# A change to a kernel

A Trainium2 kernel in Tile for eight cores. Each change is traced through the code before it is run; then its result is given, and at the end why.

## The inputs

From the reference program:

~~~python
D_MODEL = 1024
BATCH = 1
SEQ = 1024
DEPTH = 2
GRID_W = 64
CTX_LEN = 256
EPS = 1e-6
DN_HEADS = 4
DN_DK = 128
DN_DV = 128
DN_CHUNK = 64
DN_CONV_W = 3
QK_W = DN_HEADS * DN_DK
V_W = DN_HEADS * DN_DV
QKV_W = 2 * QK_W + V_W
POOL_WINDOWS = (2, 4, 8, 16)
POOL_GROUP = D_MODEL // 8
POOL_WIDTH = len(POOL_WINDOWS) * POOL_GROUP
MIX_WIDTH = V_W + POOL_WIDTH
EVEN_IN = QKV_W + V_W + 4 * DN_HEADS + POOL_WIDTH
SC_CONV_W = 3
N_EXPERTS = 16
D_EXPERT = D_MODEL // 2
EC_CAPACITY_FACTOR = 2
N_EVEN = (DEPTH + 1) // 2
N_ODD = DEPTH // 2
kernel_name = "hybrid_dit_deltanet_pool_shortconv_ecmoe"
_drawn_inputs = setup_float32
def setup_float32(seed: int = 0) -> dict:
    key = jax.random.key(0)
    ks = jax.random.split(key, 24)
    f32 = jnp.float32
    D = D_MODEL
    nrm = lambda k, shape, s: jax.random.normal(k, shape, f32) * s
    dt = jnp.exp(jax.random.uniform(ks[10], (N_EVEN, 2, DN_HEADS), f32, math.log(1e-3), math.log(1e-1)))
    return {
        "x": nrm(ks[0], (BATCH, SEQ, D), 1.0),
        "c": nrm(ks[1], (BATCH, D), 1.0),
        "ctx": nrm(ks[2], (BATCH, CTX_LEN, D), 1.0),
        "c_ctx": nrm(ks[3], (D,), 1.0),
        "ada_w": nrm(ks[4], (DEPTH, D, 6 * D), 0.5 * D ** -0.5),
        "ada_b": nrm(ks[5], (DEPTH, 6 * D), 0.02),
        "norm_mix": 1.0 + nrm(ks[6], (DEPTH, D), 0.02),
        "norm_ffn": 1.0 + nrm(ks[7], (DEPTH, D), 0.02),
        "norm_final": 1.0 + nrm(ks[8], (D,), 0.02),
        "ev_w_in": nrm(ks[9], (N_EVEN, D, EVEN_IN), D ** -0.5),
        "dn_conv": nrm(ks[11], (N_EVEN, DN_CONV_W, QKV_W), DN_CONV_W ** -0.5),
        "dn_a_log": jnp.log(jax.random.uniform(ks[12], (N_EVEN, 2, DN_HEADS), f32, 1.0, 16.0)),
        "dn_dt_bias": dt + jnp.log(-jnp.expm1(-dt)),
        "dn_norm": 1.0 + nrm(ks[13], (N_EVEN, DN_DV), 0.02),
        "pool_w": nrm(ks[14], (N_EVEN, len(POOL_WINDOWS), POOL_GROUP, POOL_GROUP), POOL_GROUP ** -0.5),
        "pool_scale": 1.0 + nrm(ks[15], (N_EVEN, POOL_WIDTH), 0.1),
        "ev_w_out": nrm(ks[16], (N_EVEN, MIX_WIDTH, D), MIX_WIDTH ** -0.5),
        "sc_w_in": nrm(ks[17], (N_ODD, D, 3 * D), D ** -0.5),
        "sc_conv": nrm(ks[18], (N_ODD, SC_CONV_W, D), SC_CONV_W ** -0.5),
        "sc_w_out": nrm(ks[19], (N_ODD, D, D), D ** -0.5),
        "router": nrm(ks[20], (DEPTH, D, N_EXPERTS), D ** -0.5),
        "w_gate": nrm(ks[21], (DEPTH, N_EXPERTS, D, D_EXPERT), D ** -0.5),
        "w_up": nrm(ks[22], (DEPTH, N_EXPERTS, D, D_EXPERT), D ** -0.5),
        "w_down": nrm(ks[23], (DEPTH, N_EXPERTS, D_EXPERT, D), D_EXPERT ** -0.5),
    }
def setup_float32(seed=0):
    import zlib
    import numpy as np
    out = dict(_drawn_inputs(seed))
    spreads = {}
    factors = {'ctx': 6.469,
     'c_ctx': 8.0,
     'norm_mix': 3.894,
     'norm_ffn': 6.113,
     'norm_final': 3.005,
     'dn_norm': 8.0}
    for name, (base, spread) in spreads.items():
        noise = np.random.default_rng([zlib.crc32(name.encode()), seed]).standard_normal(out[name].shape)
        drawn = base * np.exp(spread * noise) if base else spread * noise
        out[name] = __import__('jax').numpy.asarray(drawn.astype(out[name].dtype))
    for name, factor in factors.items():
        out[name] = (out[name] * factor).astype(out[name].dtype)
    return out
def setup_inputs():
    return {k: jnp.asarray(v).astype(jnp.bfloat16) for k, v in setup_float32(0).items()}
~~~

## The kernel

This version passes the check below. Parts that the changes do not touch are left out, as marked.

~~~python
from contextlib import ExitStack
import numpy as np
import concourse.bass as bass
from concourse import mybir
F32 = mybir.dt.float32
BF = mybir.dt.bfloat16
F16 = mybir.dt.float16
AF = mybir.ActivationFunctionType
ALU = mybir.AluOpType
AX = mybir.AxisListType
RG = [list(range(8))]
EPS = 1e-6
# ... lines 13 to 24 left out
def dbg(tc, name, ap):
    pass
def _consts():
    n = np.arange(128)
    eye = np.eye(128, dtype=np.float32)
    rev = eye[::-1].copy()
    triu = (n[:, None] <= n[None, :]).astype(np.float32)
    striu = (n[:, None] < n[None, :]).astype(np.float32)
    masks = []
# ... lines 34 to 39 left out
    for w in (2, 4, 8, 16):
# ... lines 41 to 43 left out
        a = np.zeros((64, 64), np.float32)
        for i in range(64):
            a[i, lo[i]:hi[i]] = 1.0 / (hi[i] - lo[i])
        a = a - np.eye(64, dtype=np.float32)
        f = np.zeros((128, 128), np.float32)
        f[:64, :64] = a.T
        f[64:, 64:] = a.T
        pools.append(f)
    return eye, rev, triu, striu, masks, pools
def kernel(tc, ins, outs):
    import ml_dtypes
    nc = tc.nc
# ... lines 56 to 62 stand in the diff
    pid = Y.partition_id()
    dr = pid % 2
    hd = pid // 2
    pid_v = V.partition_id()
    dr_v = pid_v % 2
    def gather(dst, src, pat, kind="repeat"):
        with tc.collective(replica_groups=RG, shared_outs=[dst], sems=1) as cc:
            inc = cc.remote_dma_broadcast_einops(dst, src, remote_sem=cc.sems[0], **{kind: pat})
            cc.wait_inc(cc.sems[0], inc, acquire=[dst])
    def after(a, b):
        tc.add_manual_dep(a.ins, b.ins.name, mybir.DependencyInfo(mybir.DependencyClass.NoSync, mybir.DependencyReason.DATA), reason="order")
    es = ExitStack()
    pp = es.enter_context(tc.sbuf_pool(name="pp", bufs=1))
    psp = es.enter_context(tc.psum_pool(name="ps", bufs=8))
    def ps(dt=F32, n=512):
        return psp.tile([128, n], dt, name="ps", tag="ps")
    pe = es.enter_context(tc.sbuf_pool(name="pe", bufs=1))
    es_mix = ExitStack()
    mp = es_mix.enter_context(tc.sbuf_pool(name="mix", bufs=1))
    es_cv = ExitStack()
    cv = es_cv.enter_context(tc.sbuf_pool(name="cv", bufs=1))
    es_pj = ExitStack()
    pj = es_pj.enter_context(tc.sbuf_pool(name="pj", bufs=1))
# ... lines 86 to 94 stand in the diff
    G.dma_start(out=rowsA[96:112, :], in_=ins["norm_mix"].rearrange("l (r p) -> (l r) p", p=128))
    G.dma_start(out=rowsA[112:128, :], in_=ins["norm_ffn"].rearrange("l (r p) -> (l r) p", p=128))
    wq = pj.tile([128, 8, 386], BF, name="wq")
    wi = ins["ev_w_in"][0].rearrange("(k p) c -> p k c", p=128)
    wg16 = pj.tile([128, 8, 16], BF, name="wg16")
    Y.dma_start(out=wg16[:], in_=wi[:, :, 2048:2064])
    perm = pp.tile([128, 128], BF, name="perm")
    Y.dma_start(out=perm[:], in_=c_perm[bass.ds(dr, 1), :, :].rearrange("o p c -> (o p) c"))
    xts = []
    def loadx(c):
        if c < 2:
            b = c + dr * (1 - 2 * c)
            src = ins["ctx"][0, bass.ds(b * 128, 128), :]
        else:
            b = (c - 2) + dr * (7 - 2 * (c - 2))
            src = ins["x"][0, bass.ds(b * 128, 128), :]
        xtc = pj.tile([128, 1024], BF, name="xt", tag="xt", bufs=10)
        xts.append(xtc)
        Y.dma_start(out=xtc[:], in_=src)
# ... lines 114 to 116 left out
        Y.dma_start(out=wq[:, :, 128 * b:128 * b + 128], in_=wi[:, :, bass.ds(hd * 128 + 512 * b, 128)])
# ... lines 118 to 124 left out
    G.dma_start(out=rowsB[9:33, :], in_=ins["sc_conv"][0].rearrange("t (r p) -> (t r) p", p=128))
    G.dma_start(out=rowsB[33:37, :], in_=ins["pool_scale"][0].rearrange("(r p) -> r p", p=128))
    G.dma_start(out=rowsB[37:38, :], in_=ins["dn_norm"][:, :])
    ab = pp.tile([128, 2], BF, name="ab")
    G.dma_start(out=ab[:, 0:1], in_=ins["dn_a_log"][:, 0, :].partition_broadcast(128).rearrange("p a b -> p (a b)"))
    G.dma_start(out=ab[:, 1:2], in_=ins["dn_dt_bias"][:, 0, :].partition_broadcast(128).rearrange("p a b -> p (a b)"))
    for c in range(3, 10):
        loadx(c)
    xown = mp.tile([128, 1024], BF, name="xown")
    Y.dma_start(out=xown[:], in_=ins["x"][0, bass.ds(pid * 128, 128), :])
# ... lines 135 to 140 stand in the diff
    ident16 = pp.tile([128, 128], F16, name="ident16")
    G.tensor_copy(ident16[:], identb)
    rev16 = pp.tile([128, 128], F16, name="rev16")
    G.tensor_copy(rev16[:], cst[:, 384:512])
    triuf = pp.tile([128, 128], F32, name="triuf")
    G.tensor_copy(triuf[:], cst[:, 128:256])
    permf = pp.tile([128, 128], F32, name="permf")
    G.tensor_copy(permf[:], perm[:])
    onesb = pp.tile([128, 128], BF, name="onesb")
    V.memset(onesb[:], 1.0)
    ones16 = pp.tile([128, 128], F16, name="ones16")
    V.memset(ones16[:], 1.0)
    onesf = pp.tile([128, 128], F32, name="onesf")
    V.memset(onesf[:], 1.0)
    nhalf = pp.tile([128, 16], F32, name="nhalf")
# ... lines 156 to 163 stand in the diff
        n = src.shape[1]
        t = pp.tile([128, 16], F32, name="rsqt", tag="rsqt", bufs=4)
        V.tensor_scalar(t[:, 0:n], src, scale, EPS, op0=ALU.mult, op1=ALU.add)
        G.tensor_tensor(out=dst, in0=t[:, 0:n], in1=nhalf[:, 0:n], op=ALU.pow)
    ccf = pp.tile([128, 2], F32, name="ccf")
    V.tensor_copy(ccf[:], cc2[:])
    cs = pp.tile([128, 2], F32, name="cs")
    S.activation(cs[:], ccf[:], AF.Exp, scale=-1.0)
    V.tensor_scalar(cs[:], cs[:], 1.0, None, op0=ALU.add)
    V.reciprocal(cs[:], cs[:])
# ... lines 174 to 191 left out
    colA = pp.tile([128, 128], F32, name="colA")
# ... lines 193 to 198 left out
    colB = pp.tile([128, 38], F32, name="colB")
    V.tensor_copy(colB[:], pB[:, 0:38])
    def AB(sc, sh, nrm, nm):
        a = pp.tile([128, 8], F32, name=nm + "a")
        V.scalar_tensor_tensor(a[:], sc, 1.0, nrm, op0=ALU.add, op1=ALU.mult)
        return a, sh
    A1x, B1x = AB(mdA[:, 8:16, 0], mdA[:, 0:8, 0], colA[:, 96:104], "m1x")
    A1c, B1c = AB(mdA[:, 8:16, 1], mdA[:, 0:8, 1], colA[:, 96:104], "m1c")
    def rowform(col, nm, ev=None):
        r = pp.tile([128, 1024], F32, name="row" + nm, tag="row" + nm, bufs=1)
        for q in range(2):
            p = ps()
            for k in range(4):
# ... lines 212 to 217 stand in the diff
    QH = mp.tile([128, 1280], F16, name="QH")
    KH = mp.tile([128, 1280], F16, name="KH")
    VH = mp.tile([128, 1280], F16, name="VH")
    rstdx = mp.tile([128, 10], F32, name="rstdx")
    gatec = mp.tile([128, 10, 2], F32, name="gatec")
    gi = dr_v * 4 + pid_v // 2
    V.tensor_copy(wq[:, :, 384:385], wg16[:, :, bass.ds(gi, 1)])
    V.tensor_copy(wq[:, :, 385:386], wg16[:, :, bass.ds(gi + 8, 1)])
    wx = pj.tile([128, 8, 386], F16, name="wx")
    wc = pj.tile([128, 8, 386], F16, name="wc")
# ... lines 228 to 235 left out
    xT = pj.tile([128, 8, 1280], BF, name="xT")
    ssx = pj.tile([128, 10], F32, name="ssx")
    rb = pj.tile([128, 1280], F32, name="rb")
    def xtile(c):
        jk = pj.tile([128, 1024], BF, name="jk", tag="jk", bufs=2)
# ... lines 241 to 244 left out
        V.tensor_copy(xT[:, :, 128 * c:128 * c + 128], p[:].rearrange("p (k t) -> p k t", k=8))
    def rstds(c0, n):
        rsq(rstdx[:, c0:c0 + n], ssx[:, c0:c0 + n], 1.0 / 1024)
        p = ps()
        for c in range(n):
# ... lines 250 to 267 stand in the diff
    for c in range(2, 6):
        xtile(c)
    rstds(2, 4)
    project(0)
    for c in range(6, 10):
# ... lines 273 to 278 stand in the diff
        for k in range(8):
            T.matmul(pb[:, 4 * b:4 * b + 4], lhsT=wq[:, k, 128 * b:128 * b + 128], rhs=bh[:, k, :], start=(k == 0), stop=(k == 7))
    bs4 = pj.tile([128, 3, 4], F32, name="bs4")
    V.tensor_copy(bs4[:], pb[:, 0:12].rearrange("p (a b) -> p a b", b=4))
    bsum = pj.tile([128, 3, 2], F32, name="bsum")
    V.tensor_add(bsum[:], bs4[:, :, 0:2], bs4[:, :, 2:4])
    bneg = pj.tile([128, 3, 2], F32, name="bneg")
    V.tensor_scalar(bneg[:], bsum[:], -1.0, None, op0=ALU.mult)
# ... lines 287 to 290 left out
    gb4 = pj.tile([128, 4, 2], F32, name="gb4")
    V.tensor_copy(gb4[:], pg[:, 0:8].rearrange("p (a b) -> p a b", b=2))
    gbi = pj.tile([128, 2, 2], F32, name="gbi")
    V.tensor_add(gbi[:], gb4[:, 0:2, :], gb4[:, 2:4, :])
    bcv = cv.tile([128, 3, 2], F32, name="bcv")
    wsum = pj.tile([128, 3], F32, name="wsum")
    V.tensor_add(wsum[:], colB[:, 0:3], colB[:, 3:6])
    V.tensor_add(wsum[:], wsum[:], colB[:, 6:9])
    V.tensor_mul(bcv[:], bsum[:], wsum[:].unsqueeze(2).broadcast_to([128, 3, 2]))
    dg = cv.tile([128, 9, 128], F16, name="dg")
    for i in range(9):
# ... lines 302 to 315 stand in the diff
    dbg(tc, "gatec", gatec[:])
    sm = lambda nm: mp.tile([128, 10], F32, name=nm)
    beta, ld, tA, tB = sm("beta"), sm("ld"), sm("tA"), sm("tB")
    S.activation(beta[:], gatec[:, :, 0], AF.Exp, scale=-1.0)
    abf = mp.tile([128, 2], F32, name="abf")
    V.tensor_copy(abf[:], ab[:])
    ea = mp.tile([128, 1], F32, name="ea")
    S.activation(ea[:], abf[:, 0:1], AF.Exp)
    V.tensor_scalar(tA[:], gatec[:, :, 1], abf[:, 1:2], None, op0=ALU.add)
    V.tensor_scalar(tB[:], tA[:], -1.0, None, op0=ALU.mult)
    V.tensor_tensor(out=tB[:], in0=tA[:], in1=tB[:], op=ALU.min)
# ... lines 327 to 333 stand in the diff
    ada_part(adaw1, 0, 48, adB[:, 32:80].unsqueeze(2), 1)
    adBr = pj.tile([128, 8, 80], F32, name="adBr")
    gather(adBr[:], adB[:], "R p f -> S p R f")
    mdB = pp.tile([128, 80], F32, name="mdB")
    V.tensor_reduce(mdB[:], adBr[:].rearrange("p r f -> p f r"), axis=AX.X, op=ALU.add)
    V.tensor_add(mdB[:], mdB[:], colA[:, 16:96])
# ... lines 340 to 387 stand in the diff
    S.activation(jk[:], xown[:], AF.Square, accum_out=sso[:])
    rso = pj.tile([128, 1], F32, name="rso")
    rsq(rso[:], sso[:], 1.0 / 1024)
    for k in range(8):
        T.transpose(po[:, 128 * k:128 * k + 128], xown[:, 128 * k:128 * k + 128], identb)
    prb = ps()
    T.matmul(prb[:, 0:128], lhsT=rso[:].broadcast_to([128, 128]), rhs=identf[:], start=True, stop=True)
    rob = pj.tile([128, 128], F32, name="rob")
    V.tensor_copy(rob[:], prb[:, 0:128])
    ho = pj.tile([128, 8, 128], F32, name="ho")
    V.tensor_mul(ho[:], po[:].rearrange("p (k t) -> p k t", k=8), rob[:].unsqueeze(1).broadcast_to([128, 8, 128]))
# ... lines 399 to 406 left out
    plr = pj.tile([128, 512], F16, name="plr")
    S.copy(plr[:], pl[:])
    plmr = pj.tile([128, 4, 128], F16, name="plmr")
    G.tensor_copy(plmr[:], plm[:])
    pgm = ps()
    for g in range(4):
        T.matmul(pgm[:, 128 * g:128 * g + 128], lhsT=plr[:, 128 * g:128 * g + 128], rhs=plmr[:, g, :], start=True, stop=True)
    gmr = pj.tile([128, 512], F16, name="gmr")
    V.tensor_copy(gmr[:], pgm[:])
    ppl = ps()
    for g in range(4):
# ... lines 418 to 585 stand in the diff
    T.matmul(pv, lhsT=ident16[:], rhs=orv[:, :, 0, :], start=True, stop=False)
    T.matmul(pv, lhsT=rev16[:], rhs=orv[:, :, 1, :], start=False, stop=True)
    osq = dp.tile([128, 512], F32, name="osq")
    S.activation(osq[:], p[:], AF.Square)
    ss4 = dp.tile([128, 4], F32, name="ss4")
    V.tensor_reduce(ss4[:], osq[:].rearrange("p (h f) -> p h f", h=4), axis=AX.X, op=ALU.add)
    rs4 = dp.tile([128, 4], F32, name="rs4")
    rsq(rs4[:], ss4[:], 1.0 / 128)
    on = dp.tile([128, 512], F16, name="on")
    for h in range(4):
        V.scalar_tensor_tensor(on[:, 128 * h:128 * h + 128], p[:, 128 * h:128 * h + 128], rs4[:, h:h + 1], sz[:, 128 * h:128 * h + 128], op0=ALU.mult, op1=ALU.mult)
    p = ps(F16, 1024)
    for h in range(4):
        T.transpose(p[:, 128 * h:128 * h + 128], on[:, 128 * h:128 * h + 128], ident16[:])
    V.tensor_scalar(mixT[:, 0:4, :], p[:, 0:512].rearrange("p (h f) -> p h f", h=4), colB[:, 37:38], None, op0=ALU.mult)
    for q in range(2):
        p = ps()
        for k in (4, 5, 6, 7, 0, 1, 2, 3):
            T.matmul(p[:], lhsT=mixT[:, k, :], rhs=wob[:, k, 512 * q:512 * q + 512], start=(k == 4), stop=(k == 3))
        sl = slice(512 * q, 512 * q + 512)
# ... lines 606 to 622 stand in the diff
        with tc.sbuf_pool(name=f"moe{layer}", bufs=1) as qp:
            h2 = qp.tile([128, 1024], F32, name="h2", tag="h2")
            ss = qp.tile([128, 1], F32, name="ss")
            rs = qp.tile([128, 1], F32, name="rs")
            S.activation(h2[:], xres[:], AF.Square, accum_out=ss[:])
            rsq(rs[:], ss[:], 1.0 / 1024)
            h2T = qp.tile([128, 8, 128], F32, name="h2T", tag="ar", bufs=2)
            pl = ps()
            for q in range(2):
                sl = slice(512 * q, 512 * q + 512)
                V.scalar_tensor_tensor(h2[:, sl], xres[:, sl], rs[:], A2r[:, sl], op0=ALU.mult, op1=ALU.mult)
# ... lines 634 to 669 left out
            for e in range(2):
# ... lines 671 to 678 left out
                for b in range(8):
                    sc = ac[:, b, e:e + 1]
# ... lines 681 to 697 left out
            pgt = ps()
# ... lines 699 to 740 left out
            for e in range(2):
                for q in range(2):
                    for r in range(8):
                        T.matmul(pc[q][:], lhsT=STa[:, r, e, :], rhs=yal[e][:, q, r, :], start=(e == 0 and r == 0), stop=(e == 1 and r == 7), skip_group_check=True)
            for q in range(2):
                V.tensor_add(xres[:, 512 * q:512 * q + 512], xres[:, 512 * q:512 * q + 512], pc[q][:])
    def hook1_0(h2a):
        V.tensor_copy(swi[0:1, 0, 0:1], h2a[0:1, 0, 0:1])
        V.tensor_copy(swi[0:1, 0, 1024:1025], h2a[0:1, 0, 0:1])
# ... lines 750 to 766 stand in the diff
        S.activation(jk[:], x1[:], AF.Square, accum_out=ss[:])
        rsq(rs[:], ss[:], 1.0 / 1024)
        xn = qp.tile([128, 1024], F16, name="xn")
        V.tensor_scalar(xn[:], x1[:], rs[:], None, op0=ALU.mult)
        p = ps(F16, 1024)
        for k in range(8):
            T.transpose(p[:, 128 * k:128 * k + 128], xn[:, 128 * k:128 * k + 128], ident16[:])
        hT = qp.tile([128, 8, 128], F16, name="hT")
        for k in range(8):
            if k % 2:
                V.tensor_scalar(hT[:, k, :], p[:, 128 * k:128 * k + 128], A1[:, k:k + 1], B1[:, k:k + 1], op0=ALU.mult, op1=ALU.add)
# ... lines 778 to 804 left out
        for q in range(2):
# ... lines 806 to 809 left out
            for i in range(4):
                k = 4 * q + i
                for t in range(3):
                    T.matmul(pcv[:, 128 * i:128 * i + 128], lhsT=scd[:, 8 * t + k, :], rhs=pad[:, k, t:t + 128], start=(t == 0), stop=(t == 2))
            V.tensor_mul(uT[:, 4 * q:4 * q + 4, :], gbs[:], v3(pcv, 4))
        for q in range(2):
            p = ps()
            for k in range(8):
                T.matmul(p[:], lhsT=uT[:, k, :], rhs=swo[:, k, 512 * q:512 * q + 512], start=(k == 0), stop=(k == 7))
            sl = slice(512 * q, 512 * q + 512)
# ... lines 820 to 826 stand in the diff
        Y.dma_start(out=nfr[:], in_=ins["norm_final"][:].partition_broadcast(128))
        ss = qp.tile([128, 1], F32, name="ss")
        rs = qp.tile([128, 1], F32, name="rs")
        jk = qp.tile([128, 1024], F32, name="jk")
        S.activation(jk[:], x1[:], AF.Square, accum_out=ss[:])
        rsq(rs[:], ss[:], 1.0 / 1024)
        ob = qp.tile([128, 1024], BF, name="ob")
        V.scalar_tensor_tensor(ob[:], x1[:], rs[:], nfr[:], op0=ALU.mult, op1=ALU.mult)
        oa = qp.tile([128, 8, 1024], BF, name="oa")
        gather(oa[:], ob[:], "R p f -> S p R f")
        Y.dma_start(out=out[0].rearrange("(r p) c -> p r c", p=128), in_=oa[:])
    es.close()
~~~

## The check

Each version is built for the chip and then run in the instruction-level simulator with its race detector on. The run must end, and the outputs must be finite and agree with the reference within bounds. A version can fail by a data race, a semaphore race, a deadlock, NaN or inf, wrong values, a read of memory that it has not written, or a refusal by the build. The simulator fills memory that was never written with NaN and refuses most reads of bytes that still belong to an earlier tile. Tile gives a tile its slot at its first write; tiles of one tag take their slots in the order in which the code first writes them, while other ready work may be reordered; a deadlock over slots is found when the kernel is built.

## Change 1, to the kernel above

~~~diff
--- before.py
+++ after.py
@@ -56,7 +56,7 @@
     V, S, G, T, Y = nc.vector, nc.scalar, nc.gpsimd, nc.tensor, nc.sync
     out = outs[0]
     eye, rev, triu, striu, masks, pools = _consts()
-    cb16 = np.concatenate([eye, triu, striu, rev] + masks, axis=1).astype(ml_dtypes.bfloat16)
+    cb16 = np.concatenate([eye, triu, striu, rev] + masks + [(triu - 1.0) * 1e30], axis=1).astype(ml_dtypes.bfloat16)
     c_b16 = nc.inline_tensor(cb16, name="c_b16")
     c_perm = nc.inline_tensor(np.stack([eye, rev]).astype(ml_dtypes.bfloat16), name="c_perm")
     c_pool = nc.inline_tensor(np.stack(pools, 1).reshape(128, 512).astype(np.float32), name="c_pool")
@@ -86,9 +86,9 @@
     cc2 = pp.tile([128, 2], BF, name="cc2")
     Y.dma_start(out=cc2[:, 0:1], in_=ins["c"][0:1, :].rearrange("o p -> p o"))
     Y.dma_start(out=cc2[:, 1:2], in_=ins["c_ctx"][:].rearrange("(p o) -> p o", o=1))
-    adaw = pj.tile([128, 6144], BF, name="adaw")
+    adaw = pj.tile([128, 6144], BF, name="adaw", tag="adaw")
     Y.dma_start(out=adaw[:, 0:2048], in_=ins["ada_w"][0, :, 0:2048])
-    cst = pp.tile([128, 11 * 128], BF, name="cst")
+    cst = pp.tile([128, 12 * 128], BF, name="cst")
     G.dma_start(out=cst[:], in_=c_b16[:, :])
     rowsA = pp.tile([128, 128], BF, name="rowsA")
     G.dma_start(out=rowsA[0:96, :], in_=ins["ada_b"].rearrange("l (r p) -> (l r) p", p=128))
@@ -135,6 +135,7 @@
     Y.dma_start(out=adaw[:, 2048:6144], in_=ins["ada_w"][0, :, 2048:6144])
     identb = cst[:, 0:128]
     striub = cst[:, 256:384]
+    nmask = cst[:, 1408:1536]
     mU = lambda i: cst[:, 512 + 128 * i:512 + 128 * (i + 1)]
     identf = pp.tile([128, 128], F32, name="identf")
     G.tensor_copy(identf[:], identb)
@@ -156,8 +157,8 @@
     V.memset(nhalf[:], -0.5)
     epsc = pp.tile([128, 1], F32, name="epsc")
     V.memset(epsc[:], EPS)
-    lnq = pp.tile([128, 1], F32, name="lnq")
-    V.memset(lnq[:], float(-0.5 * np.log(128.0)))
+    phalf = pp.tile([128, 16], F32, name="phalf")
+    V.memset(phalf[:], 0.5)
     iop = pp.tile([128, 1], F32, name="iop")
     G.iota(iop[:], [[0, 1]], base=0, channel_multiplier=1, allow_small_or_imprecise_dtypes=True)
     def rsq(dst, src, scale):
@@ -212,6 +213,13 @@
                 T.matmul(p[:, 128 * k:128 * k + 128], lhsT=col[:, 4 * q + k:4 * q + k + 1].broadcast_to([128, 128]), rhs=identf[:], start=True, stop=True)
             S.copy(r[:, 512 * q:512 * q + 512], p[:])
         return r
+    def moe_rows(layer):
+        if layer == 0:
+            sh, sc, g2 = mdB[:, 8:16], mdB[:, 16:24], mdB[:, 24:32]
+        else:
+            sh, sc, g2 = mdB[:, 56:64], mdB[:, 64:72], mdB[:, 72:80]
+        A2, B2 = AB(sc, sh, colA[:, 112 + 8 * layer:120 + 8 * layer], f"m2{layer}")
+        return rowform(A2[:], "A2"), rowform(B2, "B2"), rowform(g2, "g2")
     x1 = pp.tile([128, 1024], F32, name="x1")
     mixT = mp.tile([128, 8, 128], F16, name="mixT")
     sz = mp.tile([128, 512], F32, name="sz")
@@ -250,18 +258,20 @@
             T.matmul(p[:, 128 * c:128 * c + 128], lhsT=rstdx[:, c0 + c:c0 + c + 1].broadcast_to([128, 128]), rhs=permf[:], start=True, stop=True)
         S.copy(rb[:, 128 * c0:128 * (c0 + n)], p[:, 0:128 * n])
     up = cv.tile([128, 3, 1284], F16, name="up")
-    grow = pj.tile([128, 1280], F32, name="grow")
+    pgt = psp.tile([128, 512], F32, name="pgt", tag="ps")
     groups = [(0, 256, wc, 1), (256, 512, wx, 259), (768, 512, wx, 771)]
     def project(g):
         (t0, n, w, u0) = groups[g]
-        for b in (3, 1, 0, 2):
+        for b in (1, 0, 2):
             p = ps()
             for k in range(8):
-                T.matmul(p[:, 0:n], lhsT=w[:, k, (258 if b == 3 else 128 * b):(386 if b == 3 else 128 * b + 128)], rhs=xT[:, k, t0:t0 + n], start=(k == 0), stop=(k == 7))
-            if b == 3:
-                S.copy(grow[96:128, t0:t0 + n], p[96:128, 0:n])
-            else:
-                V.tensor_mul(up[:, b, u0:u0 + n], p[:, 0:n], rb[:, t0:t0 + n])
+                T.matmul(p[:, 0:n], lhsT=w[:, k, 128 * b:128 * b + 128], rhs=xT[:, k, t0:t0 + n], start=(k == 0), stop=(k == 7))
+            V.tensor_mul(up[:, b, u0:u0 + n], p[:, 0:n], rb[:, t0:t0 + n])
+    def gates(c0, n):
+        for c in range(c0, c0 + n):
+            w = wc if c < 2 else wx
+            for k in range(8):
+                T.matmul(pgt[:, 2 * c:2 * c + 2], lhsT=xT[:, k, 128 * c:128 * c + 128], rhs=w[:, k, 384:386], start=(k == 0), stop=(k == 7))
     xtile(0)
     xtile(1)
     rstds(0, 2)
@@ -273,6 +283,7 @@
         xtile(c)
     rstds(6, 4)
     project(1)
+    gates(0, 10)
     project(2)
     pb = ps()
     for b in range(3):
@@ -302,14 +313,11 @@
         G.tensor_scalar(dg[:, i, :], identf[:], colB[:, i:i + 1], None, op0=ALU.mult)
     for (col, v) in ((0, 1), (257, 1), (258, 0), (1283, 0)):
         V.tensor_copy(up[:, :, col:col + 1], bneg[:, :, v:v + 1])
-    pgt = ps()
-    for c in range(10):
-        T.transpose(pgt[:, 32 * c:32 * c + 32], grow[96:128, 128 * c:128 * c + 128], identf[96:128, 96:128])
     prs = ps()
     T.matmul(prs[:, 0:10], lhsT=permf[:], rhs=rstdx[:], start=True, stop=True)
     rsp = pj.tile([128, 10], F32, name="rsp")
     V.tensor_copy(rsp[:], prs[:, 0:10])
-    V.tensor_mul(gatec[:], pgt[:, 0:320].rearrange("p (c g) -> p c g", g=32)[:, :, 30:32], rsp[:].unsqueeze(2).broadcast_to([128, 10, 2]))
+    V.tensor_mul(gatec[:], pgt[:, 0:20].rearrange("p (c g) -> p c g", g=2), rsp[:].unsqueeze(2).broadcast_to([128, 10, 2]))
     for g in range(2):
         V.tensor_scalar(gatec[:, 0:2, g], gatec[:, 0:2, g], gbi[:, 1, g:g + 1], None, op0=ALU.add)
         V.tensor_scalar(gatec[:, 2:10, g], gatec[:, 2:10, g], gbi[:, 0, g:g + 1], None, op0=ALU.add)
@@ -327,7 +335,36 @@
     lastexp = S.activation(tB[:], tB[:], AF.Exp)
     V.tensor_scalar(beta[:], beta[:], 1.0, None, op0=ALU.add)
     V.reciprocal(beta[:], beta[:])
-    adaw1 = pj.tile([128, 6144], BF, name="adaw1")
+    lnsp = S.activation(tB[:], tB[:], AF.Ln, bias=1.0)
+    after(lnsp, lastexp)
+    V.scalar_tensor_tensor(tA[:], tA[:], 0.0, tB[:], op0=ALU.max, op1=ALU.add)
+    V.tensor_scalar(ld[:], tA[:], ea[:], -1.0, op0=ALU.mult, op1=ALU.mult)
+    gam, tot, egc, kdc, cdc, ngam = sm("gam"), sm("tot"), sm("egc"), sm("kdc"), sm("cdc"), sm("ngam")
+    pgc = ps()
+    T.matmul(pgc[:, 0:10], lhsT=triuf[:], rhs=ld[:], start=True, stop=True)
+    T.matmul(pgc[:, 16:26], lhsT=onesf[:], rhs=ld[:], start=True, stop=True)
+    V.tensor_copy(gam[:], pgc[:, 0:10])
+    V.tensor_copy(tot[:], pgc[:, 16:26])
+    V.tensor_scalar(ngam[:], gam[:], -1.0, None, op0=ALU.mult)
+    V.tensor_sub(kdc[:], tot[:], gam[:])
+    DU = mp.tile([128, 10, 128], F32, name="DU")
+    qdE = mp.tile([128, 10, 128], F16, name="qdE")
+    v3 = lambda p, n: p[:, 0:128 * n].rearrange("p (c t) -> p c t", t=128)
+    QS = ((0, 2), (2, 4), (6, 4))
+    for (c0, n) in QS:
+        p = ps()
+        for i in range(n):
+            T.matmul(p[:, 128 * i:128 * i + 128], lhsT=ld[:, c0 + i:c0 + i + 1].broadcast_to([128, 128]), rhs=triuf[:], start=(i == 0), stop=(i == n - 1), skip_group_check=True)
+        if c0:
+            S.activation(qdE[:, c0:c0 + n, :], v3(p, n), AF.Exp)
+        T.matmul(v3(p, n), lhsT=identb, rhs=nmask.unsqueeze(1).broadcast_to([128, n, 128]), start=False, stop=True, skip_group_check=True)
+        for i in range(n):
+            c = c0 + i
+            S.activation(DU[:, c, :], p[:, 128 * i:128 * i + 128], AF.Exp, bias=ngam[:, c:c + 1])
+    S.activation(egc[:], gam[:], AF.Exp)
+    S.activation(cdc[:], tot[:], AF.Exp)
+    lastexp2 = S.activation(kdc[:], kdc[:], AF.Exp)
+    adaw1 = pj.tile([128, 6144], BF, name="adaw1", tag="adaw")
     Y.dma_start(out=adaw1[:], in_=ins["ada_w"][1])
     adB = pp.tile([128, 80], F32, name="adB")
     ada_part(adaw, 16, 48, adB[:, 0:32].unsqueeze(2), 1)
@@ -340,48 +377,172 @@
     es_pj.close()
     es_pb = ExitStack()
     pj = es_pb.enter_context(tc.sbuf_pool(name="pb", bufs=1))
-    wzp = pj.tile([128, 8, 1024], BF, name="wzp")
+    wzp = pj.tile([128, 8, 1024], BF, name="wzp", tag="wzp")
     Y.dma_start(out=wzp[:, :, 0:512], in_=wi[:, :, 1536:2048])
     Y.dma_start(out=wzp[:, :, 512:1024], in_=wi[:, :, 2064:2576])
     plm = pj.tile([128, 4, 128], F32, name="plm")
     Y.dma_start(out=plm[:], in_=c_pool[:, :].rearrange("p (g c) -> p g c", g=4))
     pwb = pj.tile([128, 4, 128], BF, name="pwb")
     Y.dma_start(out=pwb[:], in_=ins["pool_w"][0].rearrange("g c d -> c g d"))
-    sil = pj.tile([128, 2, 1280], F32, name="sil")
-    lastsilu = None
+    pss = psp.tile([128, 512], F32, name="pss", tag="ps")
     for b in (1, 0, 2):
+        H = (QH, KH, VH)[b]
         for (t0, n, w, u0) in groups:
             p = ps()
             for t in range(3):
                 T.matmul(p[:, 0:n], lhsT=dg[:, 3 * t + b, :], rhs=up[:, b, u0 - 1 + t:u0 - 1 + t + n], start=(t == 0), stop=(t == 2))
             v = 1 if t0 == 0 else 0
-            dst = VH[:, t0:t0 + n] if b == 2 else sil[:, b, t0:t0 + n]
-            lastsilu = S.activation(dst, p[:, 0:n], AF.Silu, bias=bcv[:, b, v:v + 1], scale=1.0)
-            after(lastsilu, lastexp)
-    lnsp = S.activation(tB[:], tB[:], AF.Ln, bias=1.0)
-    after(lnsp, lastsilu)
-    lns = []
-    for b in (1, 0):
-        for (t0, n, w, u0) in groups:
-            sq = pj.tile([128, 512], F16, name="sq", tag="sq", bufs=3)
-            V.tensor_mul(sq[:, 0:n], sil[:, b, t0:t0 + n], sil[:, b, t0:t0 + n])
+            lastsilu = S.activation(H[:, t0:t0 + n], p[:, 0:n], AF.Silu, bias=bcv[:, b, v:v + 1], scale=1.0)
+            after(lastsilu, lastexp2)
+            if b < 2:
+                sq = cv.tile([128, 512], BF, name="sq", tag="sq", bufs=3)
+                V.tensor_mul(sq[:, 0:n], H[:, t0:t0 + n], H[:, t0:t0 + n])
+                for i in range(n // 128):
+                    c = 16 * (1 - b) + t0 // 128 + i
+                    T.matmul(pss[:, c:c + 1], lhsT=sq[:, 128 * i:128 * i + 128], rhs=onesb[:, 0:1], start=True, stop=True)
+        ssb = sm(f"ss{b}")
+        if b == 1:
+            skb, rki = sm("skb"), sm("rki")
+            V.tensor_scalar(ssb[:], pss[:, 0:10], EPS, None, op0=ALU.add)
+            V.reciprocal(skb[:], ssb[:])
+            V.tensor_mul(skb[:], skb[:], beta[:])
+            G.tensor_tensor(out=rki[:], in0=ssb[:], in1=phalf[:, 0:10], op=ALU.pow)
+        elif b == 0:
+            rqs = sm("rqs")
+            V.tensor_scalar(ssb[:], pss[:, 16:26], 128.0, 128.0 * EPS, op0=ALU.mult, op1=ALU.add)
+            G.tensor_tensor(out=rqs[:], in0=ssb[:], in1=nhalf[:, 0:10], op=ALU.pow)
+    es_dl = ExitStack()
+    dp = es_dl.enter_context(tc.sbuf_pool(name="dl", bufs=1))
+    wts = {}
+    def load_experts(layer, gate=None):
+        ts = []
+        for nm, sh, src in (("wut", [128, 2, 8, 512], "w_up"), ("wgt", [128, 2, 8, 512], "w_gate"), ("wdt", [128, 2, 4, 1024], "w_down")):
+            t = pe.tile(sh, BF, name=nm, tag=nm)
+            for e in range(2):
+                if gate is not None:
+                    V.tensor_copy(t[0:1, e, 0, 0:1], gate[0:1, 1, 0, 0:1])
+                Y.dma_start(out=t[:, e], in_=ins[src][layer, e].rearrange("(k p) f -> p k f", p=128))
+            ts.append(t)
+        wts[layer] = (ts[1], ts[0], ts[2])
+    rtf = []
+    for layer in range(2):
+        rt = pp.tile([128, 8, 16], BF, name="rt", tag="rt", bufs=2)
+        G.dma_start(out=rt[:], in_=ins["router"][layer].rearrange("(k p) e -> p k e", p=128))
+        r = pp.tile([128, 8, 16], F32, name="rtf", tag="rtf", bufs=2)
+        G.tensor_copy(r[:], rt[:])
+        rtf.append(r)
+    load_experts(0)
+    big = lambda nm, dt=F16, n=128, tag=None: dp.tile([128, 10, n], dt, name=nm, tag=tag or nm)
+    QS = ((0, 4), (4, 3), (7, 3))
+    bc = lambda m, n=10: m.unsqueeze(1).broadcast_to([128, n, 128])
+    sb = lambda m, c0, n: m[:, c0:c0 + n].unsqueeze(2).broadcast_to([128, n, 128])
+    cdI = big("cdI")
+    qd = qdE
+    G.tensor_tensor(out=cdI[:], in0=bc(identf[:]), in1=sb(cdc, 0, 10), op=ALU.mult)
+    G.tensor_tensor(out=qd[:, 2:10, :], in0=qdE[:, 2:10, :], in1=QH[:, 256:1280].rearrange("p (c t) -> p c t", t=128), op=ALU.mult)
+    U = big("U")
+    QK = big("QK")
+    X = big("X")
+    Yt = big("Yt")
+    Ums = [None] + [big(f"Um{lv}") for lv in range(1, 7)]
+    for (c0, n) in QS:
+        p = ps()
+        for i in range(n):
+            k_ = KH[:, 128 * (c0 + i):128 * (c0 + i) + 128]
+            T.matmul(p[:, 128 * i:128 * i + 128], lhsT=k_, rhs=k_, start=True, stop=True)
+        sl = slice(c0, c0 + n)
+        for i in range(n):
+            c = c0 + i
+            V.scalar_tensor_tensor(U[:, c, :], p[:, 128 * i:128 * i + 128], skb[:, c:c + 1], DU[:, c, :], op0=ALU.mult, op1=ALU.mult)
+        t1 = dp.tile([128, 4, 128], F16, name="t1", tag="t1", bufs=2)
+        V.tensor_tensor(out=t1[:, 0:n, :], in0=U[:, sl, :], in1=bc(mU(0), n), op=ALU.mult)
+        V.tensor_tensor(out=Yt[:, sl, :], in0=bc(ident16[:], n), in1=t1[:, 0:n, :], op=ALU.subtract)
+        V.transpose(X[:, sl, :].rearrange("p c t -> p (c t)"), Yt[:, sl, :].rearrange("p c t -> p (c t)"))
+        V.tensor_tensor(out=Ums[1][:, sl, :], in0=U[:, sl, :], in1=bc(mU(1), n), op=ALU.mult)
+    for lv in range(2, 7):
+        (G if lv in (3, 5) else V).tensor_tensor(out=Ums[lv][:], in0=U[:], in1=bc(mU(lv)), op=ALU.mult)
+    KV = big("KV", F16, 256)
+    Kd = big("Kd")
+    for (c0, n) in ((0, 5), (5, 5)):
+        p = ps(F16, 1024)
+        for i in range(n):
+            T.transpose(p[:, 128 * i:128 * i + 128], KH[:, 128 * (c0 + i):128 * (c0 + i) + 128], ident16[:])
+        sl = slice(c0, c0 + n)
+        V.tensor_tensor(out=KV[:, sl, 0:128], in0=v3(p, n), in1=sb(egc, c0, n), op=ALU.mult)
+        V.tensor_tensor(out=Kd[:, sl, :], in0=v3(p, n), in1=sb(kdc, c0, n), op=ALU.mult)
+        p = ps(F16, 1024)
+        for i in range(n):
+            T.transpose(p[:, 128 * i:128 * i + 128], VH[:, 128 * (c0 + i):128 * (c0 + i) + 128], ident16[:])
+        for i in range(n):
+            S.mul(KV[:, c0 + i, 128:256], p[:, 128 * i:128 * i + 128], rki[:, c0 + i:c0 + i + 1])
+    for (c0, n) in ((2, 4), (6, 4)):
+        p = ps()
+        for i in range(n):
+            c = c0 + i
+            T.matmul(p[:, 128 * i:128 * i + 128], lhsT=KH[:, 128 * c:128 * c + 128], rhs=QH[:, 128 * c:128 * c + 128], start=True, stop=True)
+        V.tensor_tensor(out=QK[:, c0:c0 + n, :], in0=v3(p, n), in1=DU[:, c0:c0 + n, :], op=ALU.mult)
+    Pn = big("Pn")
+    for lv in range(1, 7):
+        Um = Ums[lv]
+        for qi, (c0, n) in enumerate(QS):
             p = ps()
-            T.matmul(p[:, 0:n], lhsT=ones16[:], rhs=sq[:, 0:n], start=True, stop=True)
-            l = pj.tile([128, 512], F32, name="lnt", tag="lnt", bufs=6)
-            lastln = S.activation(l[:, 0:n], p[:, 0:n], AF.Ln, bias=epsc[:], scale=1.0)
-            after(lastln, lastsilu)
-            lns.append((b, t0, n, l))
-    for (b, t0, n, l) in lns:
-        if b == 0:
-            ei = S.activation(l[:, 0:n], l[:, 0:n], AF.Exp, scale=-0.5, bias=lnq[:])
+            for i in range(n):
+                T.matmul(p[:, 128 * i:128 * i + 128], lhsT=Um[:, c0 + i, :], rhs=X[:, c0 + i, :], start=True, stop=True)
+            S.mul(Pn[:, c0:c0 + n, :], v3(p, n), -1.0)
+        for qi, (c0, n) in enumerate(QS):
+            sl = slice(c0, c0 + n)
+            if lv < 6:
+                p3 = ps()
+                onact = qi < 2
+                for i in range(n):
+                    T.matmul(p3[:, 128 * i:128 * i + 128], lhsT=Yt[:, c0 + i, :], rhs=Pn[:, c0 + i, :], start=True, stop=not onact)
+                    if onact:
+                        T.matmul(p3[:, 128 * i:128 * i + 128], lhsT=ident16[:], rhs=X[:, c0 + i, :], start=False, stop=True)
+                if onact:
+                    S.copy(X[:, sl, :], v3(p3, n))
+                else:
+                    V.tensor_tensor(out=X[:, sl, :], in0=X[:, sl, :], in1=v3(p3, n), op=ALU.add)
+            p2 = ps()
+            for i in range(n):
+                T.matmul(p2[:, 128 * i:128 * i + 128], lhsT=Pn[:, c0 + i, :], rhs=Yt[:, c0 + i, :], start=True, stop=True)
+            V.tensor_tensor(out=Yt[:, sl, :], in0=Yt[:, sl, :], in1=v3(p2, n), op=ALU.add)
+    WU = big("WU", F16, 256)
+    MT = big("MT")
+    RT = big("RT")
+    for g in range(5):
+        c0 = 2 * g
+        p = ps()
+        for i in range(2):
+            T.matmul(p[:, 256 * i:256 * i + 256], lhsT=Yt[:, c0 + i, :], rhs=KV[:, c0 + i, :], start=True, stop=True)
+        if g % 2 == 0:
+            V.tensor_tensor(out=WU[:, c0:c0 + 2, :], in0=p[:].rearrange("p (c t) -> p c t", t=256), in1=skb[:, c0:c0 + 2].unsqueeze(2).broadcast_to([128, 2, 256]), op=ALU.mult)
         else:
-            ei = S.activation(l[:, 0:n], l[:, 0:n], AF.Exp, scale=-0.5)
-        after(ei, lastln)
-        V.tensor_mul((QH if b == 0 else KH)[:, t0:t0 + n], sil[:, b, t0:t0 + n], l[:, 0:n])
-    V.scalar_tensor_tensor(tA[:], tA[:], 0.0, tB[:], op0=ALU.max, op1=ALU.add)
-    V.tensor_scalar(ld[:], tA[:], ea[:], -1.0, op0=ALU.mult, op1=ALU.mult)
-    dbg(tc, "beta", beta[:])
-    dbg(tc, "ld", ld[:])
+            for i in range(2):
+                S.mul(WU[:, c0 + i, :], p[:, 256 * i:256 * i + 256], skb[:, c0 + i:c0 + i + 1])
+        p2 = ps()
+        for i in range(2):
+            c = c0 + i
+            T.matmul(p2[:, 128 * i:128 * i + 128], lhsT=WU[:, c, 0:128], rhs=Kd[:, c, :], start=True, stop=True)
+            if g > 0:
+                T.matmul(p2[:, 256 + 128 * i:256 + 128 * i + 128], lhsT=WU[:, c, 0:128], rhs=QK[:, c, :], start=True, stop=True)
+        V.tensor_tensor(out=MT[:, c0:c0 + 2, :], in0=cdI[:, c0:c0 + 2, :], in1=v3(p2, 2), op=ALU.subtract)
+        if g > 0:
+            V.tensor_tensor(out=RT[:, c0:c0 + 2, :], in0=qd[:, c0:c0 + 2, :], in1=p2[:, 256:512].rearrange("p (c t) -> p c t", t=128), op=ALU.subtract)
+    osend = dp.tile([128, 8, 128], F16, name="osend")
+    St = big("St")
+    for c in range(10):
+        if c < 9:
+            p = ps()
+            T.matmul(p[:, 0:128], lhsT=Kd[:, c, :], rhs=WU[:, c, 128:256], start=True, stop=(c == 0))
+            if c > 0:
+                T.matmul(p[:, 0:128], lhsT=MT[:, c, :], rhs=St[:, c, :], start=False, stop=True)
+            V.tensor_copy(St[:, c + 1, :], p[:, 0:128])
+        if c >= 2:
+            p = ps()
+            T.matmul(p[:, 0:128], lhsT=QK[:, c, :], rhs=WU[:, c, 128:256], start=True, stop=False)
+            T.matmul(p[:, 0:128], lhsT=RT[:, c, :], rhs=St[:, c, :], start=False, stop=True)
+            cc_ = c - 2
+            V.tensor_scalar(osend[:, bass.ds(cc_ + dr_v * (7 - 2 * cc_), 1), :].rearrange("p a b -> p (a b)"), p[:, 0:128], rqs[:, c:c + 1], None, op0=ALU.mult)
     po = ps(BF, 1024)
     sso = pj.tile([128, 1], F32, name="sso")
     jk = pj.tile([128, 1024], BF, name="jk")
@@ -418,168 +579,13 @@
         T.matmul(ppl[:, 128 * g:128 * g + 128], lhsT=pwb[:, g, :], rhs=gmr[:, 128 * g:128 * g + 128], start=True, stop=True)
     for g in range(4):
         V.tensor_scalar(mixT[:, 4 + g, :], ppl[:, 128 * g:128 * g + 128], colB[:, 33 + g:34 + g], None, op0=ALU.mult)
-    es_pb.close()
-    es_cv.close()
-    es_dl = ExitStack()
-    dp = es_dl.enter_context(tc.sbuf_pool(name="dl", bufs=1))
-    wob = dp.tile([128, 8, 1024], BF, name="wob")
+    wob = pj.tile([128, 8, 1024], BF, name="wob", tag="wzp")
     Y.dma_start(out=wob[:], in_=ins["ev_w_out"][0].rearrange("(k p) c -> p k c", p=128))
-    wts = {}
-    def load_experts(layer, gate=None):
-        ts = []
-        for nm, sh, src in (("wut", [128, 2, 8, 512], "w_up"), ("wgt", [128, 2, 8, 512], "w_gate"), ("wdt", [128, 2, 4, 1024], "w_down")):
-            t = pe.tile(sh, BF, name=nm, tag=nm)
-            for e in range(2):
-                if gate is not None:
-                    V.tensor_copy(t[0:1, e, 0, 0:1], gate[0:1, 1, 0, 0:1])
-                Y.dma_start(out=t[:, e], in_=ins[src][layer, e].rearrange("(k p) f -> p k f", p=128))
-            ts.append(t)
-        wts[layer] = (ts[1], ts[0], ts[2])
-    rtf = []
-    for layer in range(2):
-        rt = pp.tile([128, 8, 16], BF, name="rt", tag="rt", bufs=2)
-        G.dma_start(out=rt[:], in_=ins["router"][layer].rearrange("(k p) e -> p k e", p=128))
-        r = pp.tile([128, 8, 16], F32, name="rtf", tag="rtf", bufs=2)
-        G.tensor_copy(r[:], rt[:])
-        rtf.append(r)
-    load_experts(0)
-    pgc = ps()
-    T.matmul(pgc[:, 0:10], lhsT=triuf[:], rhs=ld[:], start=True, stop=True)
-    T.matmul(pgc[:, 16:26], lhsT=onesf[:], rhs=ld[:], start=True, stop=True)
-    gam, tot, egc, kdc, cdc = sm("gam"), sm("tot"), sm("egc"), sm("kdc"), sm("cdc")
-    V.tensor_copy(gam[:], pgc[:, 0:10])
-    V.tensor_copy(tot[:], pgc[:, 16:26])
-    S.activation(egc[:], gam[:], AF.Exp)
-    S.activation(cdc[:], tot[:], AF.Exp)
-    V.tensor_sub(kdc[:], tot[:], gam[:])
-    S.activation(kdc[:], kdc[:], AF.Exp)
-    big = lambda nm, dt=F16, n=128, tag=None: dp.tile([128, 10, n], dt, name=nm, tag=tag or nm)
-    QS = ((0, 4), (4, 3), (7, 3))
-    bc = lambda m, n=10: m.unsqueeze(1).broadcast_to([128, n, 128])
-    sb = lambda m, c0, n: m[:, c0:c0 + n].unsqueeze(2).broadcast_to([128, n, 128])
-    v3 = lambda p, n: p[:, 0:128 * n].rearrange("p (c t) -> p c t", t=128)
-    DU = big("DU", F32)
-    qd = big("qd", F32)
-    for (c0, n) in QS:
-        p = ps()
-        for i in range(n):
-            T.matmul(p[:, 128 * i:128 * i + 128], lhsT=ld[:, c0 + i:c0 + i + 1].broadcast_to([128, 128]), rhs=triuf[:], start=True, stop=True)
-        for i in range(n):
-            c = c0 + i
-            V.tensor_scalar(DU[:, c, :], p[:, 128 * i:128 * i + 128], gam[:, c:c + 1], 0.0, op0=ALU.subtract, op1=ALU.min)
-        S.activation(qd[:, c0:c0 + n, :], v3(p, n), AF.Exp)
-        S.activation(DU[:, c0:c0 + n, :], DU[:, c0:c0 + n, :], AF.Exp)
-    DI = big("DI", F32)
-    DB = big("DB", F32)
-    cdI = big("cdI", F32)
-    for (c0, n) in QS:
-        G.tensor_tensor(out=DB[:, c0:c0 + n, :], in0=DU[:, c0:c0 + n, :], in1=sb(beta, c0, n), op=ALU.mult)
-    G.tensor_tensor(out=DI[:], in0=DU[:], in1=bc(triuf[:]), op=ALU.mult)
-    G.tensor_tensor(out=cdI[:], in0=bc(identf[:]), in1=sb(cdc, 0, 10), op=ALU.mult)
-    G.tensor_tensor(out=qd[:], in0=qd[:], in1=QH[:].rearrange("p (c t) -> p c t", t=128), op=ALU.mult)
-    U = big("U")
-    QK = big("QK")
-    X = big("X")
-    Yt = big("Yt")
-    Ums = [None] + [big(f"Um{lv}") for lv in range(1, 7)]
-    for (c0, n) in QS:
-        p = ps()
-        for i in range(n):
-            k_ = KH[:, 128 * (c0 + i):128 * (c0 + i) + 128]
-            T.matmul(p[:, 128 * i:128 * i + 128], lhsT=k_, rhs=k_, start=True, stop=True)
-        sl = slice(c0, c0 + n)
-        V.tensor_tensor(out=U[:, sl, :], in0=v3(p, n), in1=DB[:, sl, :], op=ALU.mult)
-        t1 = dp.tile([128, 4, 128], F16, name="t1", tag="t1", bufs=2)
-        V.tensor_tensor(out=t1[:, 0:n, :], in0=U[:, sl, :], in1=bc(mU(0), n), op=ALU.mult)
-        V.tensor_tensor(out=Yt[:, sl, :], in0=bc(ident16[:], n), in1=t1[:, 0:n, :], op=ALU.subtract)
-        V.transpose(X[:, sl, :].rearrange("p c t -> p (c t)"), Yt[:, sl, :].rearrange("p c t -> p (c t)"))
-        V.tensor_tensor(out=Ums[1][:, sl, :], in0=U[:, sl, :], in1=bc(mU(1), n), op=ALU.mult)
-    for lv in range(2, 7):
-        (G if lv in (3, 5) else V).tensor_tensor(out=Ums[lv][:], in0=U[:], in1=bc(mU(lv)), op=ALU.mult)
-    KV = big("KV", F16, 256)
-    Kd = big("Kd")
-    for (c0, n) in ((0, 5), (5, 5)):
-        p = ps(F16, 1024)
-        for i in range(n):
-            T.transpose(p[:, 128 * i:128 * i + 128], KH[:, 128 * (c0 + i):128 * (c0 + i) + 128], ident16[:])
-        sl = slice(c0, c0 + n)
-        V.tensor_tensor(out=KV[:, sl, 0:128], in0=v3(p, n), in1=sb(egc, c0, n), op=ALU.mult)
-        V.tensor_tensor(out=Kd[:, sl, :], in0=v3(p, n), in1=sb(kdc, c0, n), op=ALU.mult)
-        p = ps(F16, 1024)
-        for i in range(n):
-            T.transpose(p[:, 128 * i:128 * i + 128], VH[:, 128 * (c0 + i):128 * (c0 + i) + 128], ident16[:])
-        S.copy(KV[:, sl, 128:256], v3(p, n))
-    for (c0, n) in ((2, 4), (6, 4)):
-        p = ps()
-        for i in range(n):
-            c = c0 + i
-            T.matmul(p[:, 128 * i:128 * i + 128], lhsT=KH[:, 128 * c:128 * c + 128], rhs=QH[:, 128 * c:128 * c + 128], start=True, stop=True)
-        V.tensor_tensor(out=QK[:, c0:c0 + n, :], in0=v3(p, n), in1=DI[:, c0:c0 + n, :], op=ALU.mult)
-    Pn = big("Pn")
-    for lv in range(1, 7):
-        Um = Ums[lv]
-        for qi, (c0, n) in enumerate(QS):
-            sl = slice(c0, c0 + n)
-            p = ps()
-            for i in range(n):
-                T.matmul(p[:, 128 * i:128 * i + 128], lhsT=Um[:, c0 + i, :], rhs=X[:, c0 + i, :], start=True, stop=True)
-            S.mul(Pn[:, sl, :], v3(p, n), -1.0)
-            p2 = ps()
-            for i in range(n):
-                T.matmul(p2[:, 128 * i:128 * i + 128], lhsT=Pn[:, c0 + i, :], rhs=Yt[:, c0 + i, :], start=True, stop=True)
-            if lv < 6:
-                p3 = ps()
-                onact = qi < 2
-                for i in range(n):
-                    T.matmul(p3[:, 128 * i:128 * i + 128], lhsT=Yt[:, c0 + i, :], rhs=Pn[:, c0 + i, :], start=True, stop=not onact)
-                    if onact:
-                        T.matmul(p3[:, 128 * i:128 * i + 128], lhsT=ident16[:], rhs=X[:, c0 + i, :], start=False, stop=True)
-                if onact:
-                    S.copy(X[:, sl, :], v3(p3, n))
-                else:
-                    V.tensor_tensor(out=X[:, sl, :], in0=X[:, sl, :], in1=v3(p3, n), op=ALU.add)
-            V.tensor_tensor(out=Yt[:, sl, :], in0=Yt[:, sl, :], in1=v3(p2, n), op=ALU.add)
-    WU = big("WU", F16, 256)
-    MT = big("MT")
-    RT = big("RT")
-    for g in range(5):
-        c0 = 2 * g
-        p = ps()
-        for i in range(2):
-            T.matmul(p[:, 256 * i:256 * i + 256], lhsT=Yt[:, c0 + i, :], rhs=KV[:, c0 + i, :], start=True, stop=True)
-        if g % 2 == 0:
-            V.tensor_tensor(out=WU[:, c0:c0 + 2, :], in0=p[:].rearrange("p (c t) -> p c t", t=256), in1=beta[:, c0:c0 + 2].unsqueeze(2).broadcast_to([128, 2, 256]), op=ALU.mult)
-        else:
-            for i in range(2):
-                S.mul(WU[:, c0 + i, :], p[:, 256 * i:256 * i + 256], beta[:, c0 + i:c0 + i + 1])
-        p2 = ps()
-        for i in range(2):
-            c = c0 + i
-            T.matmul(p2[:, 128 * i:128 * i + 128], lhsT=WU[:, c, 0:128], rhs=Kd[:, c, :], start=True, stop=True)
-            if g > 0:
-                T.matmul(p2[:, 256 + 128 * i:256 + 128 * i + 128], lhsT=WU[:, c, 0:128], rhs=QK[:, c, :], start=True, stop=True)
-        V.tensor_tensor(out=MT[:, c0:c0 + 2, :], in0=cdI[:, c0:c0 + 2, :], in1=v3(p2, 2), op=ALU.subtract)
-        if g > 0:
-            V.tensor_tensor(out=RT[:, c0:c0 + 2, :], in0=qd[:, c0:c0 + 2, :], in1=p2[:, 256:512].rearrange("p (c t) -> p c t", t=128), op=ALU.subtract)
-    osend = dp.tile([128, 8, 128], F16, name="osend")
-    St = big("St")
-    for c in range(10):
-        if c < 9:
-            p = ps()
-            T.matmul(p[:, 0:128], lhsT=Kd[:, c, :], rhs=WU[:, c, 128:256], start=True, stop=(c == 0))
-            if c > 0:
-                T.matmul(p[:, 0:128], lhsT=MT[:, c, :], rhs=St[:, c, :], start=False, stop=True)
-            V.tensor_copy(St[:, c + 1, :], p[:, 0:128])
-        if c >= 2:
-            p = ps()
-            T.matmul(p[:, 0:128], lhsT=QK[:, c, :], rhs=WU[:, c, 128:256], start=True, stop=False)
-            T.matmul(p[:, 0:128], lhsT=RT[:, c, :], rhs=St[:, c, :], start=False, stop=True)
-            cc_ = c - 2
-            V.tensor_copy(osend[:, bass.ds(cc_ + dr_v * (7 - 2 * cc_), 1), :].rearrange("p a b -> p (a b)"), p[:, 0:128])
+    g1r = rowform(mdB[:, 0:8], "g1")
+    rows0 = moe_rows(0)
     orecv = dp.tile([128, 8, 128], F16, name="orecv")
     gather(orecv[:], osend[:], "R p S f -> S p R f", kind="rearrange")
-    S.activation(sz[:], sz[:], AF.Silu)
-    g1r = rowform(mdB[:, 0:8], "g1")
+    zs = S.activation(sz[:], sz[:], AF.Silu)
     orv = orecv[:].rearrange("p (h d) f -> p h d f", d=2)
     p = ps()
     pv = p[:].rearrange("p (h f) -> p h f", h=4)
@@ -606,17 +612,13 @@
         V.tensor_mul(x1[:, sl], p[:], g1r[:, sl])
         V.tensor_add(x1[:, sl], x1[:, sl], xown[:, sl])
     es_dl.close()
+    es_pb.close()
+    es_cv.close()
     es_mix.close()
     dbg(tc, "x1", x1[:])
     lp = es.enter_context(tc.sbuf_pool(name="l1", bufs=1))
     swi = lp.tile([128, 8, 3072], BF, name="swi")
-    def moe_rows(layer):
-        if layer == 0:
-            sh, sc, g2 = mdB[:, 8:16], mdB[:, 16:24], mdB[:, 24:32]
-        else:
-            sh, sc, g2 = mdB[:, 56:64], mdB[:, 64:72], mdB[:, 72:80]
-        A2, B2 = AB(sc, sh, colA[:, 112 + 8 * layer:120 + 8 * layer], f"m2{layer}")
-        return rowform(A2[:], "A2"), rowform(B2, "B2"), rowform(g2, "g2")
+    scd = lp.tile([128, 24, 128], BF, name="scd")
     def moe(layer, rows, xres, hook1, hook2):
         A2r, B2r, g2r = rows
         wgt, wut, wdt = wts[layer]
@@ -750,17 +752,20 @@
         V.tensor_copy(swi[0:1, 0, 2048:2049], h2a[0:1, 0, 0:1])
         for j in (1, 2, 0):
             Y.dma_start(out=swi[:, :, 1024 * j:1024 * j + 1024], in_=ins["sc_w_in"][0].rearrange("(k p) c -> p k c", p=128)[:, :, 1024 * j:1024 * j + 1024])
-    rows0 = moe_rows(0)
-    moe(0, rows0, x1, hook1_0, lambda y: load_experts(1, y))
+    l1r = {}
+    def hook2_0(y):
+        for i in range(24):
+            G.tensor_scalar(scd[:, i, :], identf[:], colB[:, 9 + i:10 + i], None, op0=ALU.mult)
+        l1r["g1"] = rowform(mdB[:, 48:56], "g1")
+        l1r["rows"] = moe_rows(1)
+    moe(0, rows0, x1, hook1_0, hook2_0)
     dbg(tc, "x2", x1[:])
     A1, B1 = AB(mdB[:, 40:48], mdB[:, 32:40], colA[:, 104:112], "m11")
-    g1r = rowform(mdB[:, 48:56], "g1")
+    g1r = l1r["g1"]
     with tc.sbuf_pool(name="scm", bufs=1) as qp:
         swo = qp.tile([128, 8, 1024], BF, name="swo")
         Y.dma_start(out=swo[:], in_=ins["sc_w_out"][0].rearrange("(k p) c -> p k c", p=128))
-        scd = qp.tile([128, 24, 128], BF, name="scd")
-        for i in range(24):
-            G.tensor_scalar(scd[:, i, :], identf[:], colB[:, 9 + i:10 + i], None, op0=ALU.mult)
+        load_experts(1)
         ss = qp.tile([128, 1], F32, name="ss")
         rs = qp.tile([128, 1], F32, name="rs")
         jk = qp.tile([128, 1024], F32, name="jk")
@@ -820,7 +825,7 @@
             V.tensor_mul(jk[:, sl], p[:], g1r[:, sl])
             V.tensor_add(x1[:, sl], x1[:, sl], jk[:, sl])
     dbg(tc, "x3", x1[:])
-    rows1 = moe_rows(1)
+    rows1 = l1r["rows"]
     moe(1, rows1, x1, lambda h: None, lambda y: None)
     with tc.sbuf_pool(name="fin", bufs=1) as qp:
         nfr = qp.tile([128, 1024], BF, name="nfr")
~~~

### Trace

1. Hunks in order.
 - `cb16` gains a twelfth 128-column block; `cst` widens to 12*128, and `nmask` names columns 1408:1536.
 - `adaw` and `adaw1` share tag `adaw` in a bufs=1 pool.
 - `lnq` goes and `phalf` comes. `moe_rows` moves up.
 - Gates: `grow` and its transposes go; `gates` writes `pgt[:, 2c:2c+2]`.
 - The decay work (`gam`, `DU`, `qdE`) moves before the convolution and masks by matmul.
 - Q and K stay unnormalised; `pss`, `skb`, `rki`, `rqs` carry the norms.
 - Pool `dl` opens while `pb` and `cv` are open; `wob` takes tag `wzp`.
 - The level loop is split in two. `osend` is scaled by `rqs`.
 - Row forms, `scd` and `load_experts(1)` move.

2. Mask constant. `[eye, triu, striu, rev]` is four blocks, and the old `cst` of 11*128 leaves seven masks, so the new block starts at 11*128 = 1408. It is 0 for p<=t and -1e30 otherwise, finite in bf16. The slice matches.

3. Is there a cycle on tag `adaw`? `Y.dma_start(out=adaw1[:]...)` stands before `ada_part(adaw, 16, 48, ...)`, which still reads `adaw`. The release of `adaw` waits for all its accessors, including that later one. The DMA therefore waits for the slot, but the call on `adaw` needs nothing from `adaw1`, so it is ready work that may go ahead. Its PSUM tiles also come earlier in tag order than those of `ada_part(adaw1, ...)`. The chain is reads of `adaw`, release, DMA, reads of `adaw1`: no cycle.

4. Gates. For c=0, 1 the weight is `wc`, for c=2..9 `wx`. Each c runs k=0..7 with start at 0 and stop at 7 into two columns, the last being 18:20. Groups run one after another, and the Trainium skill's PSUM page says that `first_mm` clears bits over the bank but not data, so finished columns keep their sums. Columns 384:386 are the last two of the old slice 258:386, formerly `[30:32]` after the transpose. The output has tokens on partitions, as `gatec` expects. All `xtile` calls precede `gates(0, 10)`. `pgt` gets its slot there and holds one of eight until the `gatec` multiply.

5. Decay tiles. For (0,2): i=0 has start=True and clears the bank's bits; i=1 has start=False and finds its columns clear, so it overwrites. (2,4) and (6,4) do the same to column 511. The first product is gam_t on every partition. `qdE` reads it for c0=2 and 6, before the mask matmul with start=False adds `nmask` to set columns. Does the matmul race the read? Both touch tile `p`, so the write-after-read edge is tracked; a synchronised read inside a group is permitted by the hardware. `DU` becomes exp(gam_t - gam_j) for j<=t and exp(about -1e30)=0 elsewhere, with no inf. Chunks 0 and 1 of `qdE` are never written; `qd[:, 2:10]` is the only multiply, and `RT` reads start at g=1, chunk 2. No unwritten read.

6. Activation order. `lnsp` follows `lastexp`; `ld` needs `lnsp`; `lastexp2` needs `ld`; each Silu follows `lastexp2`. `ld` depends on `gatec`, not on any convolution result, so the added edges have no loop.

7. Norm sums. `lhsT=sq` (channels by tokens) and `rhs=onesb[:, 0:1]` give one sum per token. b=1 writes columns 0..9, b=0 writes 16..25, and b=2 writes none; reads are `0:10` and `16:26`. `ssb` of b=2 is only named, never read. `pss` holds one slot until its last read, in the b=0 pass, and until then `p` has the seven others. `phalf` is memset before use, and the pow operands are SBUF for GpSimd.

8. Algebra. With s the K norm, `skb`=beta/s². U'[j,t] = U[j,t]*s_t/s_j, and the inverse transforms alike. `KV` holds s_i*kn and, through `rki`, s_i*v, so `WU` is the old one divided by s_t after the `skb` factor. `Kd` and `QK` carry s_t on the same index, so the states and `MT` are unchanged. `QK` and `qd` carry raw q, repaired by `rqs` = (128(ss+eps))^-0.5, which holds the 128^-0.5 that `lnq` gave. `DI` had triu; masked `DU` has it too.

9. Does F16 overflow? Context modulation: `c_ctx` scaled by 8 gives shift and scale of spread about 3, with norm about 4, so projections are near 12 and s near 100. `KV`'s V half is of order 1e4 at the tail, below 65504. `QK` covers only chunks 2..9, with unscaled `c`: thousands at most. Raw K products stay in F32 PSUM until `skb`. `sq` is bf16, so squares cannot overflow.

10. Level loop. All `Pn` pieces read old X; then `p3` reads old Yt and X, `p2` reads old Yt, then Yt is updated. The three ranges are disjoint chunks, so moving the products changes no operand. PSUM needs fit eight slots.

11. Space at the delta stage, bytes per partition, 32-byte padding: pp about 31,232 (rows 16,384, x1 4,096, `cst` 3,072, the rest small); pe 49,152; mix 22,752 (`DU` 5,120, `qdE` 2,560, Q/K/V 7,680, three of 2,048, small ones); cv 13,120; pb 29,248 (`wzp`/`wob` 16,384, `ho` 4,096, others); dl 60,480 (sixteen of 2,560, two of 5,120, and 9,280 others). The total is 205,984 against about 212,800, leaving about 6,800. The pb lines 399 to 406 and some pp lines are left out; a bf16 [128,8,128] there costs 2,048. The fit is tight, but printed lines show no overflow. The earlier stage loses `grow` and one `adaw` buffer. In the MoE stage `scd` adds 6,144 to a total that cannot be formed.

12. `wob` on tag `wzp`: its DMA waits for all readers of `wzp`, which come earlier and do not need `wob`. Closing order dl, pb, cv, mix reverses opening.

13. `hook2_0` calls `moe_rows(1)`, reusing bufs=1 row tags while layer 0 may still read rows. The call site is left out. A copy into a row waits for that row's readers, at worst parking a few PSUM tiles, and no printed line makes those readers need the new rows. `load_experts(1)` stands before `moe(1, ...)` and sets `wts[1]`; its tiles wait for layer 0's reads. `scd` is written before the convolution reads it.

14. Weighing: no certain fault appears. The riskiest new access is the mid-bank read for `qdE` followed by the mask accumulation; it closes because both touch one tracked tile and `start=False` finds the bits set. The remaining doubt is SBUF space with unseen tiles. The forecast is a pass.

Verdict before the run: it passes the check (chance of passing: 76 in 100).

### Result

The version passed the check.

## Why change 1 passed

A near version produced NaN or inf:

~~~text
concourse.bass_interp.WorkerFailure: Worker process crashed during simulation: 1 (exit code 1), 2 (exit code 1), 3 (exit code 1), 4 (exit code 1), 5 (exit code 1), 6 (exit code 1), 7 (exit code 1), 8 (exit code 1)
Worker 1 raised bass_rust.NonfiniteError: dt.float32@ps_726_set:[[512, 128], [1, 128]]_acted has 6903 nonfinite elements, 42.132568359375%
(The other workers' errors are in this exception's `raised`, and on stderr.)
~~~

From that version to this one:

~~~diff
--- before.py
+++ after.py
@@ -355,5 +355,5 @@
         p = ps()
         for i in range(n):
-            T.matmul(p[:, 128 * i:128 * i + 128], lhsT=ld[:, c0 + i:c0 + i + 1].broadcast_to([128, 128]), rhs=triuf[:], start=True, stop=True, skip_group_check=True)
+            T.matmul(p[:, 128 * i:128 * i + 128], lhsT=ld[:, c0 + i:c0 + i + 1].broadcast_to([128, 128]), rhs=triuf[:], start=(i == 0), stop=(i == n - 1), skip_group_check=True)
         if c0:
             S.activation(qdE[:, c0:c0 + n, :], v3(p, n), AF.Exp)
~~~

The place that could most easily have broken is the PSUM bank that holds the decay products while `nmask` is added with `start=False`. `start=(i == 0)` keeps it right: one clear per bank. Later products find clear bits and overwrite their own columns, so all columns have their bits set when the mask matmul accumulates.

The near version had `start=True` for every `i`. By the PSUM page, each such matmul clears the bits of the whole bank, but not the data. After the last `i` only its 128 columns keep set bits. In every earlier block the mask matmul overwrites gam_t with 0 or -1e30, and `bias=ngam[:, c:c + 1]` then gives exp(-gam_j) for t >= j, which grows without bound as gam_j falls.

The message fits: a 128-by-128 activation result on a `ps` tile with 6903 nonfinite elements. 6903 = 117*118/2, the part t >= j of rows 11 to 127; the upper triangle has 8256. Likely this is the first block of a group, though the message names no instruction. `qdE` was read earlier, from intact data. With the sum kept, gam_t - gam_j is at most 0, so exp is at most 1.

On a chip. No chip run of this version is shown, and a pass in the simulator leaves that open.

The trace in hindsight. Step 5 decided it: "i=1 has start=False and finds its columns clear, so it overwrites", and the mask is added to set columns; the near version fails by that rule. Step 14 named the same access as the riskiest.

Recounted and confirmed: 1408 for `nmask`, columns 0..9 and 16..25 of `pss`, 22,752 for mix, 13,120 for cv, and 60,480 for dl.

Step 11 rested partly on unseen pp and pb lines, step 13 on the unseen call site, and step 9 on estimated magnitudes; step 10 asserted that PSUM needs fit eight slots without a count. The pass settles those doubts for this run's inputs: no space refusal, deadlock or overflow.

To carry over. When a change adds a `start=False` matmul over several column blocks of one PSUM bank, check that, of the matmuls that fill those blocks on the same 32-partition quadrants, none after the first has `start=True`: each later start clears the earlier blocks' bits there, and the addition becomes an overwrite in them.
